# A change to a kernel

A Trainium2 kernel in raw Bass. Each change is traced through the code before it is run; then its result is given, and at the end why.

## The inputs

From the reference program:

~~~python
D_MODEL = 1024
BATCH = 1
SEQ = 512
DEPTH = 2
CTX_LEN = 256
GRID_W = 64
N_MOD = 9
ATTN_WIDTH = 512
CONV_WIDTH = 256
FOURIER_WIDTH = 256
MIX_WIDTH = ATTN_WIDTH + CONV_WIDTH + FOURIER_WIDTH
N_HEADS = 4
HEAD_DIM = 64
V_DIM = 2 * HEAD_DIM
QK_WIDTH = N_HEADS * 2 * HEAD_DIM
V_WIDTH = N_HEADS * V_DIM
ATTN_IN = 2 * QK_WIDTH + V_WIDTH
CONV_IN = 2 * CONV_WIDTH
IN_WIDTH = ATTN_IN + CONV_IN + FOURIER_WIDTH
CONV_K = 31
FOURIER_GROUPS = 4
FOURIER_GDIM = FOURIER_WIDTH // FOURIER_GROUPS
D_FF = 2816
ROPE_BASE = 10000.0
ROT_AXIS = HEAD_DIM // 2
Q_BLOCK = 128
EPS = 1e-6
kernel_name = "hybrid_diffattn_conformer_fnet_macaron_dit"
~~~

The reference program's inputs, by name, type and shape:

~~~text
x: float32 [1, 512, 1024]
c: float32 [1, 1024]
ctx: float32 [1, 256, 1024]
c_ctx: float32 [1024]
w_ada: float32 [2, 1024, 9216]
b_ada: float32 [2, 9216]
g_ffn1: float32 [2, 1024]
g_mix: float32 [2, 1024]
g_ffn2: float32 [2, 1024]
w_ffn1_gate: float32 [2, 1024, 2816]
w_ffn1_up: float32 [2, 1024, 2816]
w_ffn1_down: float32 [2, 2816, 1024]
w_ffn2_gate: float32 [2, 1024, 2816]
w_ffn2_up: float32 [2, 1024, 2816]
w_ffn2_down: float32 [2, 2816, 1024]
w_in: float32 [2, 1024, 2304]
lambda_q1: float32 [2, 64]
lambda_k1: float32 [2, 64]
lambda_q2: float32 [2, 64]
lambda_k2: float32 [2, 64]
g_subln: float32 [2, 128]
w_dw: float32 [2, 31, 256]
b_dw: float32 [2, 256]
g_conv_ln: float32 [2, 256]
b_conv_ln: float32 [2, 256]
w_pw: float32 [2, 256, 256]
b_pw: float32 [2, 256]
w_fourier: float32 [2, 256, 256]
b_fourier: float32 [2, 256]
w_out: float32 [2, 1024, 1024]
g_final: float32 [1024]
~~~

## The kernel

This version passes the check below. Parts that the changes do not touch are left out, as marked.

~~~python
import math
from contextlib import ExitStack
import numpy as np
import concourse.bass as bass
from concourse import mybir
DEPTH = 2
D = 1024
LAT, CTX = 512, 256
TOK = LAT + CTX
KD = D // 128
FF = 2816
GW = 256
NG = FF // GW
HEADS = 4
HD = 64
QKW = 512
CONVW = 256
TAPS = 31
# ... lines 19 to 22 left out
RING = 3
TILE = 2048
# ... lines 25 to 29 left out
ROW = {}
_at = 0
for _name, _n in (("b_ada", 72), ("g_ffn1", 8), ("g_mix", 8), ("g_ffn2", 8), ("g_subln", 1), ("b_dw", 2),
                  ("g_conv_ln", 2), ("b_conv_ln", 2), ("b_pw", 2), ("b_fourier", 2)):
    ROW[_name] = (_at, _n)
# ... lines 35 to 43 stand in the diff
    return ONLY_LAT if norm >= 5 else BOTH
PIECES = ((0, LAT, 0), (LAT, CTX, 1), (0, LAT // 2, 0), (LAT // 2, LAT // 2, 0))
def seg_order(q):
# ... lines 47 to 74 left out
class Plan:
# ... lines 76 to 82 left out
        self.split = {}
# ... lines 84 to 87 left out
    def slot(self, key, bank=None):
        if bank is None:
            bank = self.bank
            self.bank = (bank + 1) % 8
        self.slots[key] = (self.n, bank, self.uses[bank])
        self.n += 1
        self.uses[bank] += 1
    def tile(self, key, split=True):
        self.raw[key] = len(self.tiles)
        self.tiles.append(key)
        if split:
            self.split[key] = self.nsplit
            self.nsplit += 1
    def used(self, key, slot):
        self.lastuse[key] = slot
    def ada(self, blocks):
# ... lines 104 to 109 stand in the diff
                    self.slot(("stat", 0, s))
# ... lines 111 to 120 stand in the diff
            self.slot(("side", f, g), (self.bank + 4) % 8)
    def ffn(self, f):
        ns = len(segs_of((0, 2, 3, 5)[f]))
        after = (1, 3, 4, 6)[f]
# ... lines 125 to 144 left out
            self.tile(("G", f, 0))
# ... lines 146 to 149 left out
            self.tile(("G", f, g))
# ... lines 151 to 163 left out
    def mix(self, l):
# ... lines 165 to 229 left out
        for v, s in out_order(l):
# ... lines 231 to 234 left out
            self.used(("out", l, v), ("out", l, 2 * v + 1, s))
        self.slot(("stat", 3 * l + 2, seg_order(3 * l + 2)[1]))
    def build(self):
# ... lines 238 to 245 stand in the diff
            self.mix(l)
            self.ffn(2 * l + 1)
        for t in OUT_ORDER:
            for half in range(2):
                self.slot(("xout", t, half))
# ... lines 251 to 253 left out
def trunk(nc, a):
    F, R = mybir.dt.float32, mybir.dt.float32r
    ALU, ACT, AX = mybir.AluOpType, mybir.ActivationFunctionType, mybir.AxisListType
    plan = Plan()
    ctx = ExitStack()
    with ctx:
        used = [0]
        used[0] = (nc.sbuf_base + 31) // 32 * 32
        def at(name, shape, dt, offset):
            return nc.alloc_sbuf_tensor_at(name, shape, dt, offset=offset, align_bytes=4)
        def sb(name, shape, dt=F):
            t = at(name, shape, dt, used[0])
            used[0] += 4 * math.prod(shape[1:])
            return t
        xT = sb("xT", [128, KD, TOK])
        h_at = used[0]
        h_hi = sb("h_hi", [128, KD, TOK], R)
# ... lines 271 to 277 stand in the diff
        rope_c = sb("rope_c", [128, LAT])
# ... lines 279 to 285 stand in the diff
        gate = sb("gate", [128, DEPTH, 3, KD, 2])
        gsub = sb("gsub", [128, DEPTH])
# ... lines 288 to 293 stand in the diff
        S3 = 4 * TOK
        hid_hi = at("hid_hi", [128, 2, 2, TOK], R, M)
        hid_lo = at("hid_lo", [128, 2, 2, TOK], R, M + 4 * S3)
        sil = at("sil", [128, 2, TOK], F, M + 8 * S3)
        prod = at("prod", [128, 2, TOK], F, M + 10 * S3)
        sq = at("sq", [128, 2, TOK], F, M + 12 * S3)
        std = at("std", [128, TOK], F, M + 2 * S3)
        rstd = at("rstd", [128, TOK], F, M + 3 * S3)
        tn = at("tn", [128, 2, TOK], F, M + 6 * S3)
        sqsum = at("sqsum", [128, TOK], F, M + 8 * S3)
        cpad = at("cpad", [128, KD, 32], F, M + 9 * S3)
# ... lines 305 to 317 stand in the diff
        xN = at("xN", [128, TOK // 128, CONVW], F, M + 12 * S3)
        yline = at("yline", [128, 2, LINE], F, M + 14 * S3)
        acc_at = M + 14 * S3 + 4 * 2 * LINE
        acc = at("acc", [128, 2, LINE - 2 * HALF], F, (acc_at + 31) // 32 * 32)
# ... lines 322 to 333 left out
        ps = ctx.enter_context(nc.psum_tensor("ps", [128, 8, 512], F))
        pflat = ps[:].rearrange("p b n -> p (b n)")
        def sem(name):
            return ctx.enter_context(nc.semaphore(name))
        products = sem("products")
        bank_free = [sem(f"bank_free{b}") for b in range(8)]
# ... lines 340 to 346 stand in the diff
        ctx_landed = sem("ctx_landed")
        out_landed = [sem(f"out_landed{i}") for i in range(2)]
# ... lines 349 to 352 left out
        cpad_ready = sem("cpad_ready")
        side_landed = [sem(f"side_landed{i}") for i in range(2)]
        side_summed = sem("side_summed")
        side_done = sem("side_done")
# ... lines 357 to 382 left out
        lam_dot = sem("lam_dot")
        lam_exp = sem("lam_exp")
        pad_zeroed = sem("pad_zeroed")
        block = ctx.enter_context(nc.Block())
        def lin(value, key, g, it):
# ... lines 388 to 390 left out
            step = value(key(g + 2)) - v
# ... lines 392 to 396 left out
        def wait_products(eng, key, g=None, it=None):
            eng.wait_ge(products, number(key) if g is None else lin(number, key, g, it))
        def wait_bank(pe, key, g=None, it=None):
            k0 = key if g is None else key(g)
            use = plan.slots[k0][2]
            if use or it is not None:
                pe.wait_ge(bank_free[plan.slots[k0][1]], use if g is None else lin(lambda k: plan.slots[k][2], key, g, it))
        def wait_freed(eng, key, g=None, it=None):
            k0 = key if g is None else key(g)
            eng.wait_ge(bank_free[plan.slots[k0][1]], freed(key) if g is None else lin(freed, key, g, it))
        def bank_of(key):
            return plan.slots[key][1]
        def pt(key, n=512):
            return ps[:, plan.slots[key][1], 0:n]
        def raw_of(key):
            return raw[plan.raw[key] % RING]
        arrived, total = {}, [0] * RING
        for key in plan.tiles:
            total[plan.raw[key] % RING] += 16 * {"conv": 2, "W": 4}.get(key[0], 1)
            arrived[key] = total[plan.raw[key] % RING]
        def wait_landed(eng, key, g=None, it=None):
# ... lines 418 to 432 left out
        def side_number(key):
            return side_list.index(key)
        consts = []
        def load_sizes(key):
            dst = raw_of(key)
            k = key[0]
            if k == "ada":
                _, l, b, half = key
                return [(a["w_ada"][l, 512 * half:512 * half + 512, 512 * b:512 * b + 512]
                         .rearrange("(k p) n -> p k n", p=128), dst[:].rearrange("p (k n) -> p k n", k=4))]
            if k in ("C", "S"):
                src = a["dft_cos"] if k == "C" else a["dft_sin"]
# ... lines 445 to 460 left out
            if k == "out":
                at_, src = 256 * key[2], a["w_out"]
            else:
                at_ = {"four": 2048, "V": 1024, "K": 512, "Q": 0}[k] + (256 * key[2] if k != "four" else 0)
                src = a["w_in"]
# ... lines 466 to 473 left out
        def _(sp):
            def load_tokens(t, landed):
                src = a["x"][0, 128 * t:128 * t + 128, :] if t < 4 else a["ctx"][0, 128 * (t - 4):128 * (t - 4) + 128, :]
                sp.dma_start(xnat[:, t, :], src).then_inc(landed, 16)
# ... lines 478 to 489 stand in the diff
                    return
                old = plan.tiles[t]
                if old in plan.split:
                    sp.wait_ge(w_split, plan.split[old] + 1)
                elif old[0] == "ada" and old[3] == 0:
                    sp.wait_ge(ada_half, FIRST_BLOCKS.index(old[2]) + 1)
                else:
                    wait_products(sp, plan.lastuse[old])
            def load(key):
                release(key)
                if key[0] in "GUD":
                    pairs = [(ffn_source(key[1], key[0], GW * key[2]), ffn_dst(key))]
                else:
                    pairs = load_sizes(key)
                for i, (src, dst) in enumerate(pairs):
                    sp.dma_start(dst, src).then_inc(raw_landed[plan.raw[key] % RING], 16)
            def ffn_dst(key):
                return raw_of(key)[:].rearrange("p (k n) -> p k n", k=2 if key[0] == "D" else KD)
            def in_loop(f, k, g, it):
                key = (k, f, g)
                old, later = plan.tiles[plan.raw[key] - RING], plan.tiles[plan.raw[(k, f, g + 2)] - RING]
                was, step = plan.split[old] + 1, plan.split[later] - plan.split[old]
                sp.wait_ge(w_split, it * step + was)
                sp.dma_start(ffn_dst(key), ffn_source(f, k, it * (2 * GW) + GW * g))\
                    .then_inc(raw_landed[plan.raw[key] % RING], 16)
            def side(f, g, quarters, it=None):
                if g not in SIDE_GROUPS[f]:
                    return
                l, b = SIDE_GROUPS[f][g]
                n = side_number((f, g))
                for q in quarters:
                    done = 16 * n + 4 * (q - 1)
                    if it is None:
                        if done > 0:
                            sp.wait_ge(side_summed, done)
                        src = a["w_ada"][l, 256 * q:256 * q + 256, 512 * b:512 * b + 512]
                    else:
                        sp.wait_ge(side_summed, it * 32 + done)
# ... lines 528 to 534 stand in the diff
                    f = key[1]
                    with sp.Fori(0, 3) as it:
                        for g in (3, 4):
                            in_loop(f, "G", g, it)
                            in_loop(f, "U", g, it)
                            in_loop(f, "D", g - 1, it)
                            side(f, g - 1, (2, 3), it)
                            side(f, g, (0, 1), it)
                    i += 18
# ... lines 544 to 549 stand in the diff
                if key[0] == "U" and key[2] == 0:
# ... lines 551 to 557 stand in the diff
                    side(f, g + 1, (0, 1))
            for i, t in enumerate(OUT_ORDER):
                wait_freed(sp, ("xout", t, 1))
                sp.dma_start(a["out"][0, 128 * t:128 * t + 128, :], onat[:, i % 2, :]).then_inc(out_landed[i % 2], 16)
            for i in range(2):
                sp.wait_ge(out_landed[i], 16 * (LAT // 128 // 2))
        @block.gpsimd
        def _(pool):
# ... lines 566 to 573 left out
            def attention_help(l):
# ... lines 575 to 587 left out
                for h in range(HEADS):
                    for s, (o, n) in enumerate(ms):
                        pool.wait_ge(mix_hi_done, before + h * ns + s + 1)
                        nc.gpsimd.tensor_tensor(h_lo[:, h, o:o + n], qT[:, h, o:o + n], h_hi[:, h, o:o + n].bitcast(F),
                                                ALU.subtract).then_inc(mix_ready, 1)
            for q in range(3 * DEPTH + 1):
# ... lines 594 to 598 left out
                for s, j in square_order(q):
# ... lines 600 to 604 left out
                    o, n = PIECES[s][:2]
                    pool.wait_ge(sq_done, sqcount(q, s, j))
                    if j > 1:
# ... lines 608 to 613 stand in the diff
            mm(out, wh, xl, start=False, stop=False)
            return mm(out, wl, xh, start=False, stop=stop)
        def wk(key, k):
# ... lines 617 to 619 left out
        def _(pe):
# ... lines 621 to 624 left out
            def stat(q, s):
                o, n = PIECES[s][:2]
                wait_bank(pe, ("stat", q, s))
                pe.wait_ge(squares_added, addcount(q, s, KD - 1))
                mm(pt(("stat", q, s), n), ones[:], sqsum[:, o:o + n], start=True, stop=True).then_inc(products, 1)
# ... lines 630 to 645 stand in the diff
                            last.then_inc(ada_half, 1)
                    last.then_inc(products, 1)
                    if n:
                        turn(blocks[n - 1])
                turn(blocks[-1])
            def turn(b):
                wait_freed(pe, ("ada", 0, b))
# ... lines 653 to 658 left out
                last.then_inc(products, 1)
            def ffn(f):
                q = NORM_OF[f]
                ss = segs_of(q)
                def gate_up(g, it=None):
                    for c in range(2):
                        for w in "gu":
# ... lines 666 to 670 left out
                            for k in range(KD):
                                for s, (o, n) in enumerate(ss):
# ... lines 673 to 675 left out
                                    if k == KD - 1:
                                        last.then_inc(products, 1)
# ... lines 678 to 715 left out
                def side(g, it=None):
                    if g not in SIDE_GROUPS[f]:
                        return
                    key = lambda x: ("side", f, x)
                    n16 = 16 * (side_number((f, g)) + 1)
                    pe.wait_ge(side_summed, n16 if it is None else it * 32 + n16)
                    wait_bank(pe, key, g, it)
                    rows = side_acc[:].rearrange("p v (j q n) -> p q (v j) n", q=4, n=32)
                    for q in range(4):
                        last = mm(ps[32 * q:32 * q + 32, bank_of(key(g)), 0:256].rearrange("p (j n) -> p j n", n=32),
                                  ones[:, 0:32], rows[:, q], start=True, stop=True, skip_group_check=True)
                    last.then_inc(products, 1)
# ... lines 728 to 888 left out
            def attention(l):
# ... lines 890 to 895 left out
                for i in range(steps_of(l)):
                    if i < len(us):
# ... lines 898 to 913 left out
                        last.then_inc(products, 1)
                    def turn_p(half):
# ... lines 916 to 924 left out
                        last.then_inc(products, 1)
                    if 0 <= i - 2 < len(us):
                        turn_p(0)
                    if 0 <= i - 3 < len(us):
# ... lines 929 to 939 left out
                        if t == ms[s][1] // 128 - 1:
                            last.then_inc(products, 1)
                    if 0 <= i - 2 < len(us) and us[i - 2][1] == 0:
                        turn_p(1)
# ... lines 944 to 949 stand in the diff
                pe.wait_ge(ctx_landed if s else x_landed, 16 * (n // 128))
                for j in range(KD):
                    key = ("xin", s, j)
                    wait_bank(pe, key)
                    for t in range(n // 128):
                        last = nc.tensor.transpose(ps[:, bank_of(key), 128 * t:128 * t + 128],
# ... lines 956 to 965 stand in the diff
                ffn(2 * l)
                mix(l)
                ffn(2 * l + 1)
            for i, t in enumerate(OUT_ORDER):
                pe.wait_ge(y_done, KD * (i // 2 + 1))
                for half in range(2):
# ... lines 972 to 976 left out
                    last.then_inc(products, 1)
        act_fn = nc.scalar.activation
# ... lines 979 to 985 left out
        def _(act):
            steps = [0]
            def split(key, g=None, it=None):
# ... lines 989 to 991 left out
                if s >= RING:
# ... lines 993 to 995 left out
                    else:
                        step = number(plan.lastuse[split_keys[plan.split[key(g + 2)] - RING]]) - number(old)
                        act.wait_ge(products, number(old) if it is None else it * step + number(old))
                act_fn(w_hi[s % RING][:], raw_of(k0)[:], ACT.Copy).then_inc(w_hi_done, 1)
# ... lines 1000 to 1006 left out
            def root(q, s):
# ... lines 1008 to 1010 left out
                act_fn(std[:, o:o + n], pt(key, n), ACT.Sqrt, bias=epsc[:], scale=1.0 / D).then_inc(bank_free[bank_of(key)], 1)
            def high(q, s, js=range(KD)):
                o, n, v = PIECES[s]
                for j in js:
                    act.wait_ge(t_done, hcount(q, j, s))
                    act_fn(h_hi[:, j, o:o + n], tn[:, j % 2, o:o + n], ACT.Identity,
# ... lines 1017 to 1025 stand in the diff
                    key = ("ada", 0, b)
                    if b == 3:
                        split(("G", 0, 0))
                    wait_products(act, key)
                    n = FIRST_BLOCKS.index(b)
                    if n >= 2:
                        wait_products(act, ("adaT", 0, FIRST_BLOCKS[n - 2]))
                    act_fn(part[:, n % 2, :], pt(key), ACT.Copy).then_inc(bank_free[bank_of(key)], 1)
            def ffn(f, nxt):
                ss = segs_of(NORM_OF[f])
                def hidden(g, it=None):
                    pieces = sorted(last_slots(f)) if g == 0 else range(len(ss))
                    for c in range(2):
                        for s, (o, n) in [(s, PIECES[s][:2]) for s in pieces]:
                            wait_products(act, lambda x: ("g", f, x, c, s), g, it)
                            act_fn(sil[:, c, o:o + n], pt(("g", f, g, c, s), n), ACT.Silu)\
                                .then_inc(bank_free[bank_of(("g", f, g, c, s))], 1)
# ... lines 1043 to 1046 left out
                        act_fn(hid_hi[:, g % 2, c, 0:last_o], prod[:, c, 0:last_o], ACT.Copy).then_inc(hid_hi_done, 1)
# ... lines 1048 to 1083 left out
            def mix(l):
# ... lines 1085 to 1136 left out
                def beside(i):
# ... lines 1138 to 1151 left out
                    if i == CONV_PW - 1:
                        g0, b0 = ROW["g_conv_ln"][0], ROW["b_conv_ln"][0]
# ... lines 1154 to 1176 left out
                for i in range(steps_of(l)):
                    if 0 <= i - 2 < len(us):
                        u = i - 2
                        h, s, t = us[u]
                        for half in range(2 if s == 0 else 1):
# ... lines 1182 to 1184 left out
                            act_fn(pT[:, u % 2, k0:k0 + n, :], ps[:, 6, 0:128 * n].rearrange("p (k n) -> p k n", k=n),
                                   ACT.Copy).then_inc(bank_free[6], 1)
# ... lines 1187 to 1202 left out
                for h in range(HEADS):
                    for s, (o, n) in enumerate(ms):
                        act.wait_ge(ht_done, hbefore + h * ns + s + 1)
                        act_fn(h_hi[:, h, o:o + n], qT[:, h, o:o + n], ACT.Copy).then_inc(mix_hi_done, 1)
# ... lines 1207 to 1220 left out
                high(q, first, (2, 3, 4))
                square(q, second, 6)
                high(q, first, (5, 6, 7))
# ... lines 1224 to 1249 stand in the diff
                ffn(2 * l + 1, [("G", 2 * l + 2, 0), ("U", 2 * l + 2, 0)] if l < DEPTH - 1 else [])
            for i, t in enumerate(OUT_ORDER):
                if i >= 2:
                    act.wait_ge(out_landed[i % 2], 16 * (i // 2))
                for half in range(2):
                    key = ("xout", t, half)
                    wait_products(act, key)
                    act_fn(onat[:, i % 2, 512 * half:512 * half + 512], pt(key), ACT.Copy)\
                        .then_inc(bank_free[bank_of(key)], 1)
        dve_ = nc.vector
        tt, stt = dve_.tensor_tensor, dve_.scalar_tensor_tensor
        @block.vector
        def _(dve):
            steps = [0]
            def step(ins):
                ins.then_inc(dve_step, 1)
                steps[0] += 1
                return steps[0]
            def settle(back=0):
                if steps[0] - back > 0:
                    dve.wait_ge(dve_step, steps[0] - back)
            def split(key, g=None, it=None):
# ... lines 1272 to 1276 left out
                tt(w_lo[s % RING][:], raw_of(k0)[:], w_hi[s % RING][:].bitcast(F), ALU.subtract).then_inc(w_split, 1)
            def over_rms(q, s):
                o, n = PIECES[s][:2]
                wait_freed(dve, ("stat", q, s))
                step(dve_.reciprocal(rstd[:, o:o + n], std[:, o:o + n]))
                settle()
            def scaled(q, s, js=range(KD)):
                o, n, v = PIECES[s]
                for j in js:
                    if j >= 2:
                        dve.wait_ge(h_ready, hcount(q, j - 2, s))
                    stt(out=tn[:, j % 2, o:o + n], in0=xT[:, j, o:o + n], scalar=amul[:, q // 3, q % 3, j, v:v + 1],
                        in1=rstd[:, o:o + n], op0=ALU.mult, op1=ALU.mult).then_inc(t_done, 1)
                    if j:
                        low(q, s, j - 1)
                    if j == KD - 1:
                        low(q, s, j)
            def low(q, s, j):
                o, n, v = PIECES[s]
                dve.wait_ge(h_hi_done, hcount(q, j, s))
                stt(out=h_lo[:, j, o:o + n], in0=tn[:, j % 2, o:o + n], scalar=mod[:, q // 3, 24 * (q % 3) + j, v:v + 1],
                    in1=h_hi[:, j, o:o + n].bitcast(F), op0=ALU.add, op1=ALU.subtract).then_inc(h_ready, 1)
            def ada(blocks):
                for b in blocks:
                    key = ("adaT", 0, b)
                    wait_products(dve, key)
                    dve_.tensor_copy(mod[:, 0, 4 * b:4 * b + 4, :],
# ... lines 1304 to 1309 stand in the diff
            def shift_scale(l, i):
                m = slice(24 * i, 24 * i + 16)
                for v in range(2):
                    step(tt(mod[:, l, m, v], mod[:, l, m, v], vcol[:, l, m], ALU.add))
                settle()
                g0 = ROW[("g_ffn1", "g_mix", "g_ffn2")[i]][0]
# ... lines 1316 to 1319 left out
            def gates(l, i):
                m = slice(24 * i + 16, 24 * i + 24)
                for v in range(2):
                    step(tt(mod[:, l, m, v], mod[:, l, m, v], vcol[:, l, m], ALU.add))
                settle()
                step(dve_.tensor_scalar(gate[:, l, i, :, :], mod[:, l, m, :], 1.0 if i == 1 else 0.5, None, ALU.mult))
                settle()
            def ffn(f):
                ss = segs_of(NORM_OF[f])
                i = 2 * (f % 2)
                def side(g, quarters, it=None):
                    if g not in SIDE_GROUPS[f]:
                        return
                    n = side_number((f, g))
                    def counted(extra):
                        return 16 * n + extra if it is None else it * 32 + (16 * n + extra)
                    for q in quarters:
                        landed = 16 * (2 * n + q // 2 + 1)
                        dve.wait_ge(side_landed[q % 2], landed if it is None else it * 64 + landed)
                        for k in range(2):
                            for v in range(2):
                                w, c = side_raw[q % 2][:, k, :], ccol[:, v, 2 * q + k:2 * q + k + 1]
                                m = 4 * q + 2 * k + v
                                if m < 2:
                                    ins = dve_.tensor_scalar(side_acc[:, v, :], w, c, None, ALU.mult)
                                else:
                                    dve.wait_ge(side_summed, counted(m - 1))
                                    ins = stt(out=side_acc[:, v, :], in0=w, scalar=c, in1=side_acc[:, v, :],
                                              op0=ALU.mult, op1=ALU.add)
                                ins.then_inc(side_summed, 1)
# ... lines 1350 to 1364 left out
                def hidden(g, it=None):
                    pieces = sorted(last_slots(f)) if g == 0 else range(len(ss))
                    side(g, (0, 1), it)
                    for c in range(2):
# ... lines 1369 to 1373 left out
                        for s, (o, n) in [(s, PIECES[s][:2]) for s in pieces]:
                            wait_freed(dve, lambda x: ("g", f, x, c, s), g, it)
                            wait_products(dve, lambda x: ("u", f, x, c, s), g, it)
                            tt(prod[:, c, o:o + n], sil[:, c, o:o + n], pt(("u", f, g, c, s), n), ALU.mult)\
                                .then_inc(bank_free[bank_of(("u", f, g, c, s))], 1)
# ... lines 1379 to 1382 left out
                def add(g, js, it=None):
                    for j in js:
                        for s, (o, n) in enumerate(ss):
                            wait_products(dve, lambda x: ("d", f, x, j, s), g, it)
                            stt(out=xT[:, j, o:o + n], in0=pt(("d", f, g, j, s), n), scalar=gate[:, f // 2, i, j, s:s + 1],
                                in1=xT[:, j, o:o + n], op0=ALU.mult, op1=ALU.add)\
                                .then_inc(bank_free[bank_of(("d", f, g, j, s))], 1)
                def add_one(j, s):
# ... lines 1391 to 1393 left out
                    stt(out=xT[:, j, o:o + n], in0=pt(key, n), scalar=gate[:, f // 2, i, j, v:v + 1],
                        in1=xT[:, j, o:o + n], op0=ALU.mult, op1=ALU.add).then_inc(bank_free[bank_of(key)], 1)
                def groups(g, it=None):
# ... lines 1397 to 1403 left out
                    add(g - 1, range(SIDE_AT + 1, KD), it)
                    split(lambda x: ("D", f, x), g, it)
                split(("G", f, 1))
                hidden(0)
# ... lines 1408 to 1413 stand in the diff
                groups_last = NG - 2
                hidden(groups_last)
                add(groups_last - 1, range(0, 2))
                split(("G", f, NG - 1))
# ... lines 1418 to 1435 left out
                if q == 3 * DEPTH:
# ... lines 1437 to 1439 left out
                    for s in (first, second):
# ... lines 1441 to 1443 left out
                        for j in range(KD):
                            stt(out=xT[:, j, o:o + n], in0=xT[:, j, o:o + n], scalar=ccol[:, 2, j:j + 1],
                                in1=rstd[:, o:o + n], op0=ALU.mult, op1=ALU.mult).then_inc(y_done, 1)
                    return
                if SIDE_GROUPS[f]:
                    dve.wait_ge(side_done, side_number((f, max(SIDE_GROUPS[f]))) + 1)
# ... lines 1450 to 1457 left out
                scaled(q, second)
            def mix(l):
                ms = mix_segs(l)
                ns = len(ms)
# ... lines 1462 to 1468 stand in the diff
                rest = iter([("conv", l, 0), ("conv", l, 1), ("four", l), ("Q", l, 0), ("Q", l, 1), ("K", l, 0), ("K", l, 1),
                             ("out", l, 0), ("out", l, 1), ("out", l, 2), ("out", l, 3)])
                for _ in range(3):
                    split(next(rest))
                for c in range(2):
                    for s, (o, n) in enumerate(ms):
# ... lines 1475 to 1478 left out
                        tt(yline[:, c, at0:at0 + n], pt(key, n), yline[:, c, at0:at0 + n], ALU.mult)\
                            .then_inc(bank_free[bank_of(key)], 1)
                    split(next(rest))
                settle()
                for c in range(2):
                    for s in range(ns):
                        wait_freed(dve, ("conva", l, c, s))
# ... lines 1486 to 1492 stand in the diff
                            continue
                        settle(0 if tap == TAPS - 1 and c == 1 else 1)
                        ins = stt(out=acc[:, c, 0:n_line], in0=src, scalar=w, in1=acc[:, c, 0:n_line], op0=ALU.mult, op1=ALU.add)
                        if tap < TAPS - 1:
                            step(ins)
                        else:
                            ins.then_inc(acc_ready, 1)
# ... lines 1500 to 1502 left out
                for h in range(HEADS):
# ... lines 1504 to 1511 left out
                    tt(krope[:], krope[:], rope_s[:], ALU.mult).then_inc(bank_free[bank_of(key)], 1)
                    wait_freed(dve, key)
                    settle()
                    tt(kT[:, h, 0:LAT], kT[:, h, 0:LAT], krope[:], ALU.add).then_inc(k_ready, 1)
# ... lines 1516 to 1533 left out
                def pad_q(h):
# ... lines 1535 to 1537 left out
                    for st in range(2):
                        r = slice(64 * st, 64 * st + 64)
                        ins = dve_.tensor_scalar(qpad[r, h % 2, st, 0:all_n], qT[r, h, 0:all_n], HD ** -0.5, None, ALU.mult)
# ... lines 1541 to 1560 left out
                def beside(i):
                    for s, (o, n) in enumerate(ms):
                        ao = 0 if s == 0 else C_CTX - HALF
                        if i == CONV_MEAN + s:
# ... lines 1565 to 1567 left out
                            for c in range(2):
                                ins = stt(out=acc[:, c, ao:ao + n], in0=pt(key, n), scalar=-1.0 / CONVW,
# ... lines 1570 to 1612 left out
                def add_out(j, s):
# ... lines 1614 to 1616 left out
                    stt(out=xT[:, j, o:o + n], in0=pt(key, n), scalar=gate[:, l, 1, j, v:v + 1], in1=xT[:, j, o:o + n],
                        op0=ALU.mult, op1=ALU.add).then_inc(bank_free[bank_of(key)], 1)
# ... lines 1619 to 1638 left out
            dve_.memset(cpad[:], 0.0).then_inc(pad_zeroed, 1)
            def take_tokens(s):
                o, n = BOTH[s]
                for j in range(KD):
# ... lines 1643 to 1681 stand in the diff
                ffn(2 * l)
                mix(l)
                ffn(2 * l + 1)
# ... lines 1685 to 1691 stand in the diff
        ang = 2.0 * np.pi * ((i[:, None] * i[None, :]) % n) / n
        return (np.cos(ang) * norm).astype(np.float32), (np.sin(ang) * norm).astype(np.float32)
# ... lines 1694 to 1710 left out
    sel = np.zeros((128, 2), np.float32)
# ... lines 1712 to 1715 left out
WEIGHTS = ("x", "ctx", "w_ada", "w_ffn1_gate", "w_ffn1_up", "w_ffn1_down", "w_ffn2_gate", "w_ffn2_up", "w_ffn2_down",
           "w_in", "w_pw", "w_fourier", "w_out")
def kernel(**inputs):
# ... lines 1719 to 1721 left out
    arr = {k: np.ascontiguousarray(inputs[k]) for k in WEIGHTS}
    def stack(parts):
# ... lines 1724 to 1730 stand in the diff
    a = {k: nc.dram_tensor(f"in_{k}", v.shape, mybir.dt.from_np(v.dtype), kind="ExternalInput").ap() for k, v in arr.items()}
    a["out"] = nc.dram_tensor("out_0", (1, LAT, D), mybir.dt.float32, kind="ExternalOutput").ap()
    trunk(nc, a)
    r = run_bass_kernel_spmd(nc, [{f"in_{k}": v for k, v in arr.items()}], core_ids=[0])
    return r.results[0]["out_0"]
~~~

## The check

Each version is built for the chip and then run in the instruction-level simulator with its race detector on. The run must end, and the outputs must be finite and agree with the reference within bounds. A version can fail by a data race, a semaphore race, a deadlock, NaN or inf, wrong values, a read of memory that it has not written, or a refusal by the build. The simulator fills memory that was never written with NaN and refuses most reads of bytes that still belong to an earlier tile. The race detector takes semaphore waits and drains, with what follows from them, as order. Queue order serves between TensorE's matmuls and transposes, except in the row-tile case below; on another engine it does not order a compute instruction's write after an earlier compute instruction's read, whatever the distance. It also counts as data races, when nothing orders them, two engines on one PSUM bank and 32-partition quadrant, reads included; two matmuls from different row tiles of one tiling mode into one bank and quadrant; and two Pool instructions in which different Q7 cores both read or both write the same 16 partitions, the cores being counted from each operand's start partition. A wait on an engine's compute instruction covers its earlier compute instructions. Most reads of SBUF or PSUM bytes last written under another tensor's name are refused, padding included.

## Change 1, to the kernel above

~~~diff
--- before.py
+++ after.py
@@ -35,9 +35,10 @@
     _at += _n
 NROW = _at
 NADA = 9 * D // 512
-FIRST_BLOCKS = (0, 1, 2, 3, 4, 5, NADA - 1)
+FIRST_BLOCKS = (0, 1, 2, 3, 4, 5)
 BEFORE, BETWEEN = FIRST_BLOCKS[:4], FIRST_BLOCKS[4:]
-SIDE_GROUPS = ({g: (0, 6 + g) for g in range(NG)}, {g: (1, g - 1) for g in range(1, NG)},
+IN_RING = [(4, 0), (4, 1), (5, 0)]
+SIDE_GROUPS = ({g: (0, 6 + g) for g in range(NG)}, {g: (1, g - 1) if g else (0, NADA - 1) for g in range(NG)},
                {g: (1, NG - 2 + g) for g in range(1, NADA - (NG - 1) + 1)}, {})
 SIDE_AT = 5
 def segs_of(norm):
@@ -104,6 +105,9 @@
         def bank(i):
             return (self.bank + i) % 8 if blocks is BETWEEN else None
         for n, b in enumerate(blocks):
+            if b == 2:
+                for i in range(3):
+                    self.slot(("vec", i))
             if b == 3:
                 self.tile(("G", 0, 0))
                 for s in seg_order(0):
@@ -111,10 +115,10 @@
             self.slot(("ada", 0, b), bank(n % 2))
             if n:
                 self.slot(("adaT", 0, blocks[n - 1]), bank(2 + (n - 1) % 2))
-            self.tile(("ada", 0, b, 0), split=False)
-            self.tile(("ada", 0, b, 1), split=False)
-            self.used(("ada", 0, b, 0), ("ada", 0, b))
-            self.used(("ada", 0, b, 1), ("ada", 0, b))
+            for half in range(2):
+                if (b, half) in IN_RING:
+                    self.tile(("ada", 0, b, half), split=False)
+                    self.used(("ada", 0, b, half), ("ada", 0, b))
         self.slot(("adaT", 0, blocks[-1]), bank(2 + (len(blocks) - 1) % 2))
     def side(self, f, g):
         if g in SIDE_GROUPS[f]:
@@ -238,8 +242,8 @@
         for s in (1, 0):
             for j in range(KD):
                 self.slot(("xin", s, j))
-            for i in range(4 if s else 0):
-                self.slot(("vec", i))
+            if s:
+                self.slot(("vec", 3))
         self.ada(BEFORE)
         for l in range(DEPTH):
             self.ffn(2 * l)
@@ -271,7 +275,9 @@
         h_lo_at = used[0]
         h_lo = sb("h_lo", [128, KD, TOK], R)
         raw = [sb(f"raw{i}", [128, TILE]) for i in range(RING)]
+        w_hi_at = used[0]
         w_hi = [sb(f"w_hi{i}", [128, TILE], R) for i in range(RING)]
+        w_lo_at = used[0]
         w_lo = [sb(f"w_lo{i}", [128, TILE], R) for i in range(RING)]
         ones = sb("ones", [128, 128])
         ident = sb("ident", [128, 128])
@@ -279,7 +285,7 @@
         rope_s = sb("rope_s", [128, LAT])
         dft = sb("dft", [128, 2, 128])
         vcol = sb("vcol", [128, DEPTH, NROW])
-        wdw = sb("wdw", [128, DEPTH, TAPS, 2])
+        wdw = sb("wdw", [128, 128])
         ccol = sb("ccol", [128, 3, KD])
         mod = sb("mod", [128, DEPTH, 72, 2])
         amul = sb("amul", [128, DEPTH, 3, KD, 2])
@@ -288,6 +294,7 @@
         epsc = sb("epsc", [128, 1])
         neglam = sb("neglam", [128, DEPTH])
         nb = sb("nb", [128, 2, 2])
+        sums_at = used[0]
         sums = sb("sums", [128, 2, 2])
         rs = sb("rs", [128, 2, 2])
         M = (used[0] + 31) // 32 * 32
@@ -305,13 +312,18 @@
         side_raw = [at(f"side_raw{i}", [128, 2, 512], F, M + 14 * S3 + 4096 * i) for i in range(2)]
         side_acc = at("side_acc", [128, 2, 512], F, M + 14 * S3 + 8192)
         side_col = at("side_col", [128, 8, 32], F, M + 12 * S3)
+        ada_places = [h_at, h_at + 4 * TILE, h_at + 8 * TILE, h_lo_at, h_lo_at + 4 * TILE, h_lo_at + 8 * TILE,
+                      w_hi_at + 8 * TILE, w_lo_at + 8 * TILE, M + 14 * S3]
+        ada_homes = [(b, half) for b in BEFORE for half in range(2)] + [(5, 1)]
+        ada_buf = {key: at(f"ada_buf{i}", [128, TILE], F, ada_places[i]) for i, key in enumerate(ada_homes)}
         sel = at("sel", [128, 2], F, M + 9 * S3 + 1024)
-        lamw = at("lamw", [128, 4], F, M + 9 * S3 + 1024 + 8)
+        lamw = at("lamw", [128, 4], F, sums_at)
         xnat = at("xnat", [128, TOK // 128, D], F, M)
-        vstage = at("vstage", [128, 4, 128], F, M + 10 * S3)
+        vstage = at("vstage", [128, 3, 128], F, M + 10 * S3)
+        tapstage = at("tapstage", [128, 128], F, M + 9 * S3 + 1024 + 64)
         lamv = at("lamv", [128, DEPTH, 4, HD], F, M + 10 * S3 + 2048)
         lamp = at("lamp", [128, HD], F, M + 10 * S3 + 2048 + 2048)
-        part = at("part", [128, 2, 512], F, M + 10 * S3)
+        part = at("part", [128, 2, 512], F, M + 14 * S3 + 8192)
         kT = at("kT", [128, HEADS, TOK], F, M)
         qT = at("qT", [128, HEADS, TOK], F, M + 4 * S3)
         vN = at("vN", [128, TOK // 128, QKW], F, M + 8 * S3)
@@ -340,7 +352,10 @@
         raw_landed = [sem(f"raw_landed{i}") for i in range(RING)]
         w_hi_done = sem("w_hi_done")
         w_split = sem("w_split")
+        ada_landed = {key: sem(f"ada_landed{i}") for i, key in enumerate(ada_homes)}
         const_landed = sem("const_landed")
+        cond_landed = sem("cond_landed")
+        taps_landed = sem("taps_landed")
         ident_landed = sem("ident_landed")
         tables_landed = sem("tables_landed")
         x_landed = sem("x_landed")
@@ -478,12 +493,22 @@
             sp.dma_start(ident[:], a["ident"]).then_inc(ident_landed, 16)
             for t in (4, 5):
                 load_tokens(t, ctx_landed)
-            for src, dst in ((a["vec0"], vstage[0:NROW, 0, :]), (a["vec1"], vstage[0:NROW, 1, :]),
-                             (a["vecw"], vstage[0:4 * TAPS, 2, :]), (a["vecc"], vstage[0:3 * KD, 3, :]), (a["sel"], sel[:]),
-                             (a["lams"].broadcast_to((128, DEPTH * 4 * HD)), lamv[:].rearrange("p l i n -> p (l i n)"))):
-                sp.dma_start(dst, src).then_inc(const_landed, 16)
+            for src, dst in ((a["vecc"], vstage[0:3 * KD, 2, :]), (a["sel"], sel[:])):
+                sp.dma_start(dst, src).then_inc(cond_landed, 16)
             for t in range(4):
                 load_tokens(t, x_landed)
+            def load_ada(b, half):
+                src = a["w_ada"][0, 512 * half:512 * half + 512, 512 * b:512 * b + 512]
+                sp.dma_start(ada_buf[(b, half)][:].rearrange("p (k n) -> p k n", k=4),
+                             src.rearrange("(k p) n -> p k n", p=128)).then_inc(ada_landed[(b, half)], 16)
+            for b in BEFORE[:3]:
+                for half in range(2):
+                    load_ada(b, half)
+                if b == 0:
+                    for src, dst in ((a["vec0"], vstage[0:NROW, 0, :]), (a["vec1"], vstage[0:NROW, 1, :]),
+                                     (a["lams"].broadcast_to((128, DEPTH * 4 * HD)), lamv[:].rearrange("p l i n -> p (l i n)"))):
+                        sp.dma_start(dst, src).then_inc(const_landed, 16)
+                    sp.dma_start(tapstage[:], a["vecw"]).then_inc(taps_landed, 16)
             def release(key):
                 t = plan.raw[key] - RING
                 if t < 0:
@@ -528,7 +553,10 @@
                         src = a["w_ada"][l, 256 * q:256 * q + 256, bass.ds(it * 1024 + 512 * b, 512)]
                     sp.dma_start(side_raw[q % 2][:], src.rearrange("(k p) n -> p k n", p=128)).then_inc(side_landed[q % 2], 16)
             order = list(plan.tiles)
-            i = 0
+            load(("G", 0, 0))
+            for half in range(2):
+                load_ada(3, half)
+            i = 1
             while i < len(order):
                 key = order[i]
                 if key[0] == "G" and key[2] == 3:
@@ -544,6 +572,9 @@
                     continue
                 load(key)
                 i += 1
+                if key == ("ada", 0, 5, 0):
+                    wait_products(sp, ("xin", 0, KD - 1))
+                    load_ada(5, 1)
                 if key == ("U", 0, 0):
                     for dst, name in ((rope_c[:], "rope_cos"), (rope_s[:], "rope_sin"), (dft[:], "dft_groups")):
                         sp.dma_start(dst, a[name]).then_inc(tables_landed, 16)
@@ -551,7 +582,11 @@
                     f = key[1]
                     if f == 1:
                         wait_products(sp, ("O", 0, HEADS - 1, len(mix_segs(0)) - 1))
-                    side(f, 0, (0, 1))
+                    if f:
+                        side(f, 0, (0, 1))
+                if key[0] == "G" and key[1:] == (0, 1):
+                    wait_products(sp, ("ada", 0, 5))
+                    side(0, 0, (0, 1))
                 if key[0] == "D":
                     f, g = key[1], key[2]
                     side(f, g, (2, 3))
@@ -608,6 +643,7 @@
                         pool.wait_ge(squares_added, addcount(q, s, j - 1))
                     nc.gpsimd.tensor_tensor(sqsum[:, o:o + n], sqsum[:, o:o + n], sq[:, j % 2, o:o + n], ALU.add)\
                         .then_inc(squares_added, 1)
+        VECTORS = ((NROW, vstage[:, 0, :]), (NROW, vstage[:, 1, :]), (128, tapstage[:]), (3 * KD, vstage[:, 2, :]))
         mm = nc.tensor.matmul
         def mm3(out, wh, wl, xh, xl, start, stop):
             mm(out, wh, xh, start=start, stop=False)
@@ -630,16 +666,24 @@
             def ada(blocks):
                 pe.wait_ge(cpad_ready, 4)
                 for n, b in enumerate(blocks):
+                    if b == 2:
+                        pe.wait_ge(const_landed, 16 * 3)
+                        turn_vector(0)
+                        turn_vector(1)
+                        pe.wait_ge(taps_landed, 16)
+                        turn_vector(2)
                     if b == 3:
                         for s in seg_order(0):
                             stat(0, s)
                     key = ("ada", 0, b)
                     wait_bank(pe, key)
                     for k in range(KD):
-                        if k % 4 == 0:
+                        q, home = k % 4, (b, k // 4)
+                        if k % 4 == 0 and home in IN_RING:
                             wait_landed(pe, key + (k // 4,))
-                        q = k % 4
-                        src = raw_of(key + (k // 4,))[:].rearrange("p (k n) -> p k n", k=4)
+                        elif k % 4 == 0:
+                            pe.wait_ge(ada_landed[home], 16)
+                        src = (raw_of(key + (k // 4,)) if home in IN_RING else ada_buf[home])[:].rearrange("p (k n) -> p k n", k=4)
                         last = mm(ps[32 * q:32 * q + 32, bank_of(key), :], cpad[:, k, :], src[:, q, :],
                                   start=(k < 4), stop=(k >= 4), skip_group_check=True)
                         if k == 3:
@@ -944,6 +988,10 @@
                     for key in extras(l, i):
                         extra(key)
                 pe.wait_ge(exp_done, e_before + 2 * len(us))
+            def turn_vector(i):
+                wait_bank(pe, ("vec", i))
+                n, src = VECTORS[i]
+                nc.tensor.transpose(ps[:, bank_of(("vec", i)), 0:n], src[0:n], ident[0:n, 0:n]).then_inc(products, 1)
             pe.wait_ge(ident_landed, 16)
             for s in (1, 0):
                 o, n = BOTH[s]
@@ -956,10 +1004,8 @@
                                                    xnat[:, o // 128 + t, 128 * j:128 * j + 128], ident[:])
                     last.then_inc(products, 1)
                 if s:
-                    pe.wait_ge(const_landed, 16 * N_CONST)
-                    for i, n in enumerate((NROW, NROW, 2 * 2 * TAPS, 3 * KD)):
-                        wait_bank(pe, ("vec", i))
-                        nc.tensor.transpose(ps[:, bank_of(("vec", i)), 0:n], vstage[0:n, i, :], ident[0:n, 0:n]).then_inc(products, 1)
+                    pe.wait_ge(cond_landed, 16 * 2)
+                    turn_vector(3)
             pe.wait_ge(pool_const, 2)
             ada(BEFORE)
             for l in range(DEPTH):
@@ -1017,9 +1063,13 @@
                            bias=mod[:, q // 3, 24 * (q % 3) + j, v:v + 1], scale=1.0).then_inc(h_hi_done, 1)
             def ada(blocks):
                 for b in blocks:
-                    if b == 1:
+                    if b == 0:
                         for s, j in square_order(0):
                             square(0, s, j)
+                    if b == 2:
+                        take_vector(0, vcol[:, 0, :])
+                        take_vector(1, vcol[:, 1, :])
+                        take_vector(2, wdw[:])
                     if b == 3:
                         for s in seg_order(0):
                             root(0, s)
@@ -1224,26 +1274,26 @@
                 square(q, second, 7)
                 root(q, second)
                 high(q, second)
-            for i, (n, dst) in enumerate(((NROW, vcol[:, 0, :]), (NROW, vcol[:, 1, :]),
-                                          (4 * TAPS, wdw[:].rearrange("p l t c -> p (l t c)")),
-                                          (3 * KD, ccol[:].rearrange("p i k -> p (i k)")))):
+            def take_vector(i, dst):
                 wait_products(act, ("vec", i))
-                act_fn(dst, ps[:, bank_of(("vec", i)), 0:n], ACT.Copy).then_inc(bank_free[bank_of(("vec", i))], 1)
+                act_fn(dst, ps[:, bank_of(("vec", i)), 0:VECTORS[i][0]], ACT.Copy).then_inc(bank_free[bank_of(("vec", i))], 1)
+            take_vector(3, ccol[:].rearrange("p i k -> p (i k)"))
             act.wait_ge(pool_const, 2)
             wait_freed(act, ("vec", 3))
-            act.wait_ge(lam_dot, 1)
-            act_fn(lamw[:, 0:2 * DEPTH], lamw[:, 0:2 * DEPTH], ACT.Exp).then_inc(lam_exp, 1)
             act.wait_ge(pad_zeroed, 1)
             for v in range(2):
                 act_fn(cpad[:, :, v], ccol[:, v, :], ACT.Silu).then_inc(cpad_ready, 1)
                 act_fn(ccol[:, v, :], ccol[:, v, :], ACT.Silu).then_inc(cpad_ready, 1)
             ada(BEFORE)
+            act.wait_ge(lam_dot, 1)
+            act_fn(lamw[:, 0:2 * DEPTH], lamw[:, 0:2 * DEPTH], ACT.Exp).then_inc(lam_exp, 1)
             high(0, 1, (0,))
             split(("U", 0, 0))
             high(0, 1, (1,))
             high(0, 1, range(2, KD))
+            high(0, 0, range(0, 5))
             ada(BETWEEN)
-            high(0, 0)
+            high(0, 0, range(5, KD))
             for l in range(DEPTH):
                 ffn(2 * l, [("V", l, 0), ("V", l, 1)])
                 mix(l)
@@ -1304,6 +1354,7 @@
                                      ps[:, bank_of(key), 0:8].rearrange("p (j v) -> p j v", v=2)).then_inc(bank_free[bank_of(key)], 1)
                     if b == 1:
                         over_rms(0, 1)
+                        over_rms(0, 0)
                         split(("G", 0, 0))
                 for b in blocks:
                     wait_freed(dve, ("adaT", 0, b))
@@ -1408,6 +1459,9 @@
                 split(("U", f, 1))
                 split(("D", f, 0))
                 side_end(0)
+                if f == 1:
+                    dve.wait_ge(side_done, side_number((1, 0)) + 1)
+                    gates(0, 2)
                 with dve.Fori(0, (NG - 3) // 2) as it:
                     groups(1, it)
                     groups(2, it)
@@ -1462,7 +1516,8 @@
                 n_line = LAT if ns == 1 else LAT + HALF + CTX
                 gates(l, 1)
                 shift_scale(l, 2)
-                gates(l, 2)
+                if l:
+                    gates(l, 2)
                 for c in range(2):
                     for at0 in (0, C_LAT + LAT, C_CTX + CTX)[:ns + 1]:
                         step(dve_.memset(yline[:, c, at0:at0 + HALF], 0.0))
@@ -1486,7 +1541,7 @@
                 b0 = ROW["b_dw"][0]
                 for tap in range(TAPS):
                     for c in range(2):
-                        w = wdw[:, l, tap, c:c + 1]
+                        w = wdw[:, 62 * l + 2 * tap + c:62 * l + 2 * tap + c + 1]
                         src = yline[:, c, tap:tap + n_line]
                         if tap == 0:
                             step(dve_.tensor_scalar(acc[:, c, 0:n_line], src, w, vcol[:, l, b0 + c:b0 + c + 1], ALU.mult, ALU.add))
@@ -1643,39 +1698,42 @@
                     key = ("xin", s, j)
                     wait_products(dve, key)
                     dve_.tensor_copy(xT[:, j, o:o + n], pt(key, n)).then_inc(bank_free[bank_of(key)], 1)
+            def lambda_dots():
+                dve.wait_ge(const_landed, 16 * 3)
+                for l in range(DEPTH):
+                    for i in range(2):
+                        settle()
+                        step(tt(lamp[:], lamv[:, l, 2 * i, :], lamv[:, l, 2 * i + 1, :], ALU.mult))
+                        settle()
+                        ins = dve_.reduce_sum(lamw[:, 2 * l + i:2 * l + i + 1], lamp[:], AX.X)
+                        if l == DEPTH - 1 and i == 1:
+                            ins.then_inc(lam_dot, 1)
+                        else:
+                            step(ins)
+            def lambdas():
+                dve.wait_ge(lam_exp, 1)
+                for l in range(DEPTH):
+                    step(tt(neglam[:, l:l + 1], lamw[:, 2 * l + 1:2 * l + 2], lamw[:, 2 * l:2 * l + 1], ALU.subtract))
+                    settle()
+                    step(dve_.tensor_scalar(neglam[:, l:l + 1], neglam[:, l:l + 1], -LAM_INIT[l], None, ALU.add))
+                    wait_freed(dve, ("vec", l))
+                    g0 = ROW["g_subln"][0]
+                    step(dve_.tensor_scalar(gsub[:, l:l + 1], vcol[:, l, g0:g0 + 1], 1.0 - LAM_INIT[l], None, ALU.mult))
             take_tokens(1)
-            dve.wait_ge(const_landed, 16 * N_CONST)
-            for l in range(DEPTH):
-                for i in range(2):
-                    settle()
-                    step(tt(lamp[:], lamv[:, l, 2 * i, :], lamv[:, l, 2 * i + 1, :], ALU.mult))
-                    settle()
-                    ins = dve_.reduce_sum(lamw[:, 2 * l + i:2 * l + i + 1], lamp[:], AX.X)
-                    if l == DEPTH - 1 and i == 1:
-                        ins.then_inc(lam_dot, 1)
-                    else:
-                        step(ins)
-            dve.wait_ge(lam_exp, 1)
-            for l in range(DEPTH):
-                step(tt(neglam[:, l:l + 1], lamw[:, 2 * l + 1:2 * l + 2], lamw[:, 2 * l:2 * l + 1], ALU.subtract))
-                settle()
-                step(dve_.tensor_scalar(neglam[:, l:l + 1], neglam[:, l:l + 1], -LAM_INIT[l], None, ALU.add))
-                wait_freed(dve, ("vec", l))
-                g0 = ROW["g_subln"][0]
-                step(dve_.tensor_scalar(gsub[:, l:l + 1], vcol[:, l, g0:g0 + 1], 1.0 - LAM_INIT[l], None, ALU.mult))
             take_tokens(0)
+            dve.wait_ge(cpad_ready, 4)
+            lambda_dots()
+            ada(BEFORE)
             for i in range(4):
                 wait_freed(dve, ("vec", i))
-            dve.wait_ge(cpad_ready, 4)
-            ada(BEFORE)
             shift_scale(0, 0)
             scaled(0, 1, (0, 1))
             split(("U", 0, 0))
             scaled(0, 1, range(2, KD))
-            over_rms(0, 0)
+            scaled(0, 0)
             ada(BETWEEN)
             gates(0, 0)
-            scaled(0, 0)
+            lambdas()
             for l in range(DEPTH):
                 if l:
                     gates(l, 0)
@@ -1685,7 +1743,6 @@
 LAM_INIT = [0.8 - 0.6 * math.exp(-0.3 * l) for l in range(DEPTH)]
 SWAP = [(i + 16) % 32 for i in range(32)]
 SMALL = ("dft_cos", "dft_sin", "dft_cos_ctx", "dft_sin_ctx")
-N_CONST = 6
 def shape_tables():
     def dft(n, norm):
         i = np.arange(n)
@@ -1724,7 +1781,7 @@
         return np.ascontiguousarray(np.concatenate([np.asarray(p).reshape(-1, 128) for p in parts], axis=0))
     for l in range(DEPTH):
         arr[f"vec{l}"] = stack([np.asarray(inputs[n])[l] for n in ROW])
-    arr["vecw"] = stack([inputs["w_dw"]])
+    arr["vecw"] = stack([inputs["w_dw"], np.zeros((128 - 4 * TAPS, 128), np.float32)])
     arr["vecc"] = stack([inputs["c"], inputs["c_ctx"], inputs["g_final"]])
     arr["lams"] = np.ascontiguousarray(np.stack([np.asarray(inputs[n]) for n in ("lambda_q1", "lambda_k1", "lambda_q2", "lambda_k2")], axis=1)).reshape(1, -1)
     arr.update(shape_tables())
~~~

### Trace

1. Hunks in order.
- FIRST_BLOCKS loses block 17. IN_RING names three ring tiles. SIDE_GROUPS[1] gains g=0 -> (0,17).
- Plan.ada takes vec 0..2 slots at b=2 and tiles only for IN_RING; build keeps vec 3.
- Addresses: wdw becomes [128,128]; ada_buf lies over h_hi, h_lo, w_hi[2], w_lo[2] and side_raw; lamw lies over sums; tapstage is new; part moves onto side_acc.
- Semaphores: nine ada_landed, cond_landed, taps_landed.
- SP: new load order, ada (5,1), and side(0,0) held until ada 5.
- PE: turn_vector at b=2, and ada reads ada_buf.
- ACT: squares at b=0, vectors at b=2, Exp after ada(BEFORE), high(0,0) cut at 5.
- DVE: over_rms(0,0) earlier, gates(0,2) in f=1, wdw index, new prologue.
- Host: vecw padded.

2. Space. wdw grows from 496 to 512 bytes. Summing the printed sb calls gives 157036 bytes before and 157052 after, counted from an aligned base. Both round up to 157056, so M does not move. lamw takes sums' 16 bytes, and part ends at M+14*S3+12288, exactly where side_acc ended. No new limit arises.

3. Overlaps with S3=3072. xnat ends at M+8*S3. cpad is M+9*S3..+1024, sel follows for 8 bytes, tapstage spans +1088..+1600. vstage is 1536 bytes at M+10*S3, lamv starts at +2048 and lamp at +4096. These are disjoint. Host rows: 124 plus 4 zero rows is 128, and column 62*l+2*tap+c is the old (l,t,c) order.

4. Do the slots agree with PE order? xin ctx takes banks 0..7, vec3 bank 0, xin lat 1..7,0. Then ada0=1, ada1=2, adaT0=3, vec0..2=4,5,6, ada2=7, adaT1=0, stats=1,2, ada3=3, adaT2=4, adaT3=5. PE issues the vectors before ada 2, the stats before ada 3, and each turn after the next block. That matches. The next bank is 6, as with the old total of 30 slots.

5. Who writes ada_buf before PE reads it? Each half has its own semaphore, and `pe.wait_ge(ada_landed[home], 16)` demands all 16 increments, which the Trainium skill (DMA page) says is the only value meaning the data has landed. When is it overwritten? ACT's `high` into h_hi and DVE's `low` into h_lo come after ada(BEFORE), where ACT waited for products of ada 3 and DVE for adaT 3. Split 2 writes w_hi[2] and w_lo[2] later still, in full. The PE reads are covered.

6. part on side_acc. PE reads part for adaT 5; DVE waits for that product in ada(BETWEEN) before the first side in hidden(0). side_acc's first write (m<2) covers all columns for both v. For (5,1), the side_raw DMA follows `wait_products(sp, ("ada", 0, 5))`. Ordered.

7. Constants. const_landed totals 48 over three DMAs and PE and DVE both wait 16*3; cond_landed is 32 over two, and PE waits it before using vec 3 or sel; tapstage has its own wait. Each transpose input is rows [0:n], all written: 107, 107, 128, 24. ACT copies vcol and wdw by ("vec", i), and DVE waits all four freed before shift_scale.

8. Can the prologue lock? DVE takes ctx then lat tokens, waits cpad_ready 4 (ACT reaches it after vec 3), then does the lambda dots. ACT's squares at b=0 need only tokens and Pool. PE does ada 0, ada 1, adaT 0, the vectors, ada 2, adaT 1, both stats. DVE stops in over_rms after adaT 1; ACT's root at b=3 needs only the stats, which need squares already issued. That frees DVE, which then finishes G00's split. ACT's Exp after ada(BEFORE) needs lam_dot, which DVE sent earlier. No cycle.

9. The cut at 5: DVE runs scaled(0,0) entirely before ada(BETWEEN). At j=6, low(5) waits for h_hi 5, which ACT issues only after ada(BETWEEN). Does ACT's ada(BETWEEN) need DVE in between? It waits ada 4, adaT 2, ada 5, adaT 3, all PE products. Banks 2..5 for BETWEEN (the four ctx gate/up slots taking 6,7,0,1) had stat, ada3, adaT2, adaT3, all freed by then. The exact PE place of ada(BETWEEN) is in omitted lines, but the old ACT program ran it before any high(0,0), so it cannot depend on lat h. ACT therefore advances, and DVE follows. adaT 4 and 5 wait only for ACT's copies.

10. Ring. G00 is tile 0. Assuming U00, (4,0), (4,1), (5,0), G01 follow, releases are G00's split, U00's split, then ada_half>=5 for G01, all reached. ada_half is still counted per block, so index+1 holds: 5 and 6. SP's hold after G01 needs (5,1), loaded right after (5,0). D00 is loaded after G01 and U01 on SP, so quarters 0,1 still precede 2,3.

11. Side numbering. f=0 gives 0..10, f=1 now 11..21. For (1,0), SP's q=0 wait is 16*11-4=172, which is group 10 through q=2, the last user of that buffer. Landed is 16*(22+1). In the loops b rises by one per g, so the it-multiples 32, 64 and 1024 hold; the first looped group differs only by its constant.

12. gates(0,2) needs mod columns 64..71: block 16 from f=0 g=10, and block 17 from f=1 g=0. DVE waits side_done for (1,0) before it, and the first add reading gate[:,0,2] is in groups(1). mix(1) keeps its own call. No gate is stale.

13. Does side_raw for (1,0) hit yline or acc? The load now starts right after U(1,0), behind the wait for O's last head. Attention buffers and their late readers are in omitted lines; the printed wait follows the last `O` product of PE's attention loop, and convolution steps stand inside that loop. Nothing printed touches the region later. DVE's side_acc write follows its own mix.

14. lamw on sums: Exp and lambdas finish before mix first uses sums, DVE's reads preceding every later DVE increment that ACT waits for. Closed.

15. Weighing: no certain fault was found. The riskiest new accesses are ada_buf over h_hi/h_lo, closed by ACT's and DVE's waits in ada(BEFORE), and the early side load for (1,0), guarded by the O wait with some lines unseen. The forecast is that the version passes.

Verdict before the run: it passes the check (chance of passing: 77 in 100).

### Result

The version passed the check. It also gave the right result on a Trainium2 chip.

## Why change 1 passed

A near version failed with a data race:

~~~text
RaceCondition: Single-core race (core 0)
WRITE(part_108) without proper synchronization with prior op WRITE(vstage_104) that updates const_landed to 16, but this WRITE only waited on const_landed >= 0. The prior op is SDMA packets on HWDGE queue of SP (qSPDynamicHW) engines 0 (#11 on engine 0).
Prior Instruction I-141 :  SP DMACopy out=[dt.float32@vstage_104_set:[[384, 107], [1, 128]]] in=[dt.float32@in_vec0_set:[[128, 107], [1, 128]]] queue=qSPDynamicHW mode=Copy oob_is_err=True cce_op=AluOpType.bypass single_packet=False ant_dge_precooked=True  update:S[const_landed]+=16
[cut]
~~~

From that version to this one:

~~~diff
--- before.py
+++ after.py
@@ -295,4 +295,5 @@
         neglam = sb("neglam", [128, DEPTH])
         nb = sb("nb", [128, 2, 2])
+        sums_at = used[0]
         sums = sb("sums", [128, 2, 2])
         rs = sb("rs", [128, 2, 2])
@@ -317,5 +318,5 @@
         ada_buf = {key: at(f"ada_buf{i}", [128, TILE], F, ada_places[i]) for i, key in enumerate(ada_homes)}
         sel = at("sel", [128, 2], F, M + 9 * S3 + 1024)
-        lamw = at("lamw", [128, 4], F, M + 9 * S3 + 1024 + 8)
+        lamw = at("lamw", [128, 4], F, sums_at)
         xnat = at("xnat", [128, TOK // 128, D], F, M)
         vstage = at("vstage", [128, 3, 128], F, M + 10 * S3)
@@ -323,5 +324,5 @@
         lamv = at("lamv", [128, DEPTH, 4, HD], F, M + 10 * S3 + 2048)
         lamp = at("lamp", [128, HD], F, M + 10 * S3 + 2048 + 2048)
-        part = at("part", [128, 2, 512], F, M + 10 * S3)
+        part = at("part", [128, 2, 512], F, M + 14 * S3 + 8192)
         kT = at("kT", [128, HEADS, TOK], F, M)
         qT = at("qT", [128, HEADS, TOK], F, M + 4 * S3)
~~~

The place that could most easily have broken is the partial-sum buffer `part`. ACT writes it with `act_fn(part[:, n % 2, :], pt(key), ACT.Copy)` from block 0 on. In the kernel before the change it already stood at `M + 10 * S3`, on top of `vstage`. It was protected there because PE waited `const_landed, 16 * N_CONST` and transposed every vector before `ada(BEFORE)`.

The change removes that order. The vec0 and vec1 DMAs are issued after block 0's tiles, and PE waits `const_landed, 16 * 3` only at `b == 2`. At the old address `part[:, 0, :]` spans 2048 bytes and covers all 1536 bytes of `vstage`, so the copy for block 0 writes those bytes with no wait on those DMAs ahead of it. DVE's `const_landed` wait in `lambda_dots` does not order ACT's copy.

The near version's message names this: WRITE(part) had waited only on `const_landed >= 0` against the DMA write of `vstage` from vec0. The writer is ACT's copy for block 0: that copy is the only printed writer of `part`, block 1 writes the other half, and blocks 2 and 4 come after PE's wait. The repair also moves `lamw`, which the message does not concern.

Here `part` is at `M + 14 * S3 + 8192`, clear of `vstage`. It shares bytes with `side_acc`, whose first write follows DVE's wait for adaT 5 in `ada(BETWEEN)`. The rule comes from the code's addresses and the message: an engine write that comes after an SP-queue DMA's write to the same bytes needs a wait between them. The near version on a chip: not run.

The trace in hindsight. The forecast was right. Step 6 decided it: `part` on `side_acc` is ordered by DVE's wait for adaT 5 before the first side write. Step 7 found the three `const_landed` increments, 48. The trace never asked why `part` had to leave `vstage`, and step 15 ranked other accesses as riskiest.

The recounted figures hold: 157036 and 157052 bytes, 30 slots, side wait 172.

Step 9's banks, step 10's "Assuming" order, step 13's later readers and step 14's first use of `sums` rest on left-out lines. The pass settles these doubts for the simulator's run, and the chip run gave the right result.

To carry over. When a load is moved later in a prologue, list every buffer that shares its staging bytes, and check that each writer to them still comes after a wait for the load and its last reader.
